# A change to a kernel

A Trainium2 kernel in raw Bass for eight cores. Each change is traced through the code before it is run; then its result is given, and at the end why.

## The inputs

From the reference program:

~~~python
D_MODEL = 1024
BATCH = 16
SEQ = 2048
DEPTH = 2
HEAD_DIM = 64
ROPE_THETA = 10000.0
BLOCK = 128
NORM_EPS = 1e-6
NEG_INF = -1e30
DA_HEADS = D_MODEL // (2 * HEAD_DIM)
DA_QK = DA_HEADS * 2 * HEAD_DIM
DA_V = DA_HEADS * 2 * HEAD_DIM
WINDOW = 128
SW_HEADS = D_MODEL // HEAD_DIM
SW_KV_HEADS = 4
SW_GROUP = SW_HEADS // SW_KV_HEADS
FFN_HIDDEN = ((8 * D_MODEL // 3 + 255) // 256) * 256
N_A = DEPTH // 2
N_B = DEPTH - N_A
def setup_inputs(seed: int = 0) -> dict:
    key = jax.random.key(seed)
    ks = jax.random.split(key, 24)
    f32 = jnp.float32
    def w(k, shape, fan_in):
        return jax.random.normal(k, shape, f32) * (fan_in ** -0.5)
    def gain(k, shape):
        return 1.0 + 0.02 * jax.random.normal(k, shape, f32)
    x = jax.random.normal(ks[0], (BATCH, SEQ, D_MODEL), f32)
    offset = jax.random.randint(ks[1], (BATCH, 1), 0, 4096, dtype=jnp.int32)
    positions = jnp.arange(SEQ, dtype=jnp.int32)[None, :] + offset
    return {
        'x': x,
        'positions': positions,
        'attn_norm': gain(ks[2], (DEPTH, D_MODEL)),
        'ffn_norm': gain(ks[3], (DEPTH, D_MODEL)),
        'w_gate_up': w(ks[4], (DEPTH, D_MODEL, 2 * FFN_HIDDEN), D_MODEL),
        'w_down': w(ks[5], (DEPTH, FFN_HIDDEN, D_MODEL), FFN_HIDDEN),
        'da_w_qkv': w(ks[6], (N_A, D_MODEL, 2 * DA_QK + DA_V), D_MODEL),
        'da_q_norm': gain(ks[7], (N_A, 2, HEAD_DIM)),
        'da_k_norm': gain(ks[8], (N_A, 2, HEAD_DIM)),
        'da_lambda': 0.1 * jax.random.normal(ks[9], (N_A, 4, HEAD_DIM), f32),
        'da_subln': gain(ks[10], (N_A, 2 * HEAD_DIM)),
        'da_w_o': w(ks[11], (N_A, DA_V, D_MODEL), DA_V),
        'kv_norm': gain(ks[12], (D_MODEL,)),
        'w_kv': w(ks[13], (D_MODEL, 2 * SW_KV_HEADS * HEAD_DIM), D_MODEL),
        'k_norm': gain(ks[14], (HEAD_DIM,)),
        'sw_w_q': w(ks[15], (N_B, D_MODEL, SW_HEADS * HEAD_DIM), D_MODEL),
        'sw_q_norm': gain(ks[16], (N_B, HEAD_DIM)),
        'sw_sinks': 0.5 * jax.random.normal(ks[17], (N_B, SW_HEADS), f32),
        'sw_w_o': w(ks[18], (N_B, SW_HEADS * HEAD_DIM, D_MODEL), SW_HEADS * HEAD_DIM),
    }
~~~

## The kernel

This version passes the check below. Parts that the changes do not touch are left out, as marked.

~~~python
import math
from contextlib import ExitStack
import numpy as np
import concourse.bass as bass
import concourse.mybir as mybir
from concourse.bass_utils import run_bass_kernel_spmd
F32 = mybir.dt.float32
BF16 = mybir.dt.bfloat16
I32 = mybir.dt.int32
ALU = mybir.AluOpType
AF = mybir.ActivationFunctionType
AX = mybir.AxisListType
D = 1024
S_LEN = 2048
NSEQ = 2
T = 512
NST = 4
NMT = S_LEN // T
NT = NSEQ * NMT
HID = 2816
NHC = 22
NDN = 11
# ... lines 23 to 29 stand in the diff
P_QN0, P_KN0, P_SUB, P_KN1, P_QN1 = 40, 41, 42, 43, 44
P_SINK = 45
P_LAM = 61
P_INVF = 61 + 256
NPC = P_INVF + 1
C_ID, C_MCUR, C_MPREV, C_BONES, C_OMEAN, C_RPERM = 0, 128, 256, 384, 512, 640
NCC = 768
SLABS = ["qk%d" % n for n in range(8)] + ["v0_%d_%d" % (hf, q) for hf in range(2) for q in range(2)]
# ... lines 38 to 40 left out
NSLAB = len(SLABS)
SLAB_ID = {s: i for i, s in enumerate(SLABS)}
def layers(s):
    return s < NT, s >= 1
def job_order(s):
    l0, l1 = layers(s)
    a = [(0, j) for j in range(16)] if l0 else []
# ... lines 48 to 58 stand in the diff
    l0, l1 = layers(s)
    return (4 if l1 else 0) + (8 if l0 else 0)
VB = [sum(n_values(q) for q in range(s)) for s in range(NT + 2)]
def swa_units(mt):
    units = []
    for st in range(NST):
# ... lines 65 to 72 left out
def prob_bases():
    bw, ba, n = [], [], 0
    for s in range(NT + 1):
        l0, l1 = layers(s)
# ... lines 77 to 82 left out
def norm_order():
    order = [(0, 0)]
    for s in range(NT + 1):
        l0, l1 = layers(s)
        order += [(3, s - 1)] if l1 else []
        if l0:
# ... lines 89 to 101 stand in the diff
    out, i, j, ca, cb = [], 0, 0, 0.0, 0.0
    while i < len(a) or j < len(b):
        if j == len(b) or (i < len(a) and ca / ta <= cb / tb):
            ca += cost(a[i])
            out.append(a[i])
            i += 1
        else:
            cb += cost(b[j])
            out.append(b[j])
# ... lines 111 to 135 stand in the diff
        for k in range(nu + 1):
            if k < nu:
                units.append(("sS", k))
            if k > 0:
                units.append(("sAV", k - 1))
    return out + weave(units, vals) + ([("halo",)] if l1 else [])
def x_items(s):
    l0, l1 = layers(s)
# ... lines 144 to 168 left out
def y_items(s):
    l0, l1 = layers(s)
# ... lines 171 to 216 left out
for _c in range(8):
    PROLOGUE += [("sq", 0, _c), ("ss", 0, _c)]
PROLOGUE += [("rst", 0)] + [("nm", 0, c) for c in range(8)]
ITEMS = [z_items(s) + x_items(s) + y_items(s) for s in range(NT + 1)]
def item_slabs(s, it):
    kind = it[0]
    if kind == "raw":
# ... lines 224 to 230 stand in the diff
        return ["gu%s_%d" % (kind[1], it[1])]
    if kind in ("dn0", "dn1"):
        b = it[1] * NHC + it[2] * 11
        return ["%s_%d" % (kind, k) for k in range(b // 16, (b + 10) // 16 + 1)]
    return []
def load_order():
    order = []
    for s in range(NT + 1):
        seen = set()
        for it in ITEMS[s]:
            for name in item_slabs(s, it):
                if name not in seen:
                    seen.add(name)
                    order.append((s, name))
    return order
# ... lines 246 to 256 stand in the diff
    dr = {}
    dr["x"] = nc.dram_tensor("x", [NT, 128, 8, T], F32, kind="ExternalInput").ap()
    dr["pos"] = nc.dram_tensor("pos", [NSEQ, S_LEN], I32, kind="ExternalInput").ap()
    dr["w"] = nc.dram_tensor("w", [NSLAB, 128, 2048], F32, kind="ExternalInput").ap()
    dr["params"] = nc.dram_tensor("params", [128, NPC], F32, kind="ExternalInput").ap()
    dr["consts"] = nc.dram_tensor("consts", [128, NCC], F32, kind="ExternalInput").ap()
    out_d = nc.dram_tensor("out", [NT, 128, 8, T], F32, kind="ExternalOutput").ap()
    wscr = nc.dram_tensor("wscr", [NSLAB, 128, 2048], BF16).ap()
    def sb(name, shape, dt):
        return es.enter_context(nc.sbuf_tensor(name, shape, dt))
    def sem(name):
        return es.enter_context(nc.semaphore(name))
    KT0 = sb("KT0", [128, 8, S_LEN], BF16)
    V0 = sb("V0", [128, 16, 8, 130], BF16)
    xb = sb("xb", [128, NX, T], F32)
    hA = sb("hA", [128, 8, T], BF16)
    hB = sb("hB", [128, 8, T], BF16)
    hC = sb("hC", [128, 8, T], BF16)
    ob = sb("ob", [128, NST, D], BF16)
    hid = sb("hid", [128, NHC, T], BF16)
    K1T = sb("K1T", [128, 2, 640], BF16)
    V1 = sb("V1", [128, 5, 4, 66], BF16)
    ring = [sb("ring%d" % i, [128, 2048], BF16) for i in range(NRING)]
# ... lines 280 to 282 left out
    sqj = [sb("sqj%d" % i, [128, T], BF16) for i in range(2)]
    qnb = [sb("qnb%d" % i, [128, T], BF16) for i in range(3)]
    gate = [sb("gate%d" % i, [128, T], F32) for i in range(2)]
    rj = gate
    t1 = [sb("t1_%d" % i, [128, T], F32) for i in range(2)]
# ... lines 288 to 292 left out
    rn = sb("rn", [128, T], F32)
# ... lines 294 to 298 left out
    prm = sb("prm", [128, NPC], F32)
    epsb = sb("epsb", [128, 1], F32)
    eps128 = sb("eps128", [128, 1], F32)
    lam2 = sb("lam2", [128, 2], F32)
    neglam = sb("neglam", [128, 1], F32)
# ... lines 304 to 316 stand in the diff
    p_g = [sem("p_g0"), sem("p_g1")]
    p_u = [sem("p_u0"), sem("p_u1")]
# ... lines 319 to 325 stand in the diff
    d_h = [sem("d_h%d" % k) for k in range(4)]
# ... lines 327 to 335 stand in the diff
        return cbf[:, off:off + n]
    def slab_view(n, stride):
        return ring[n % NRING][:].rearrange("p (kc n) -> p kc n", n=stride)
    def xc(t, c):
        return xb[:, (8 * t + c) % NX, :]
    def x_loads(t, c):
        return sum(1 for q in range(t + 1) for k in range(8) if (8 * q + k) % NX == (8 * t + c) % NX)
    def x_ready(t, c):
        return x_in[(8 * t + c) % NX], 16 * x_loads(t, c)
# ... lines 345 to 350 stand in the diff
        if name.startswith("qk"):
            return p_raw, JB[s] + JOBS[s].index((0, 2 * int(name[2:]) + 1)) + 1
        if name == "k1":
            return p_raw, JB[s] + JOBS[s].index((1, 1)) + 1
        if name.startswith("q1"):
            return p_raw, JB[s] + JOBS[s].index((1, 2 * int(name[3:]) + 3)) + 1
        if name.startswith("v0"):
            return p_v, VB[s] + (4 if l1 else 0) + 4 * int(name[3]) + 4
        if name == "v1":
            return p_v, VB[s] + 4
        l, k = int(name[2]), int(name[4:])
        t = s - l
        if name.startswith("wo"):
            return p_wo[l], 8 * t + 2 * k + 2
        if name.startswith("gu"):
            return p_u[l], NHC * t + k + 1
        if k == NDN - 1:
            return p_dn[l], 8 * t + 8
        return p_dsl[l], 10 * t + k + 1
    def rope_done(n):
        return (d_rope, (n + 1) // 2), (g_rope, n // 2)
    def rope_row(s, k):
# ... lines 373 to 376 left out
        return K1T[:, j, 128:640] if j < 2 else q1T[:, j - 2, :]
    def halo_count(t):
        return 2 * (t - t // NMT)
    def pe_program(pe):
        arrived = set()
        def weights(s, name):
# ... lines 383 to 389 stand in the diff
            for kc in kcs:
                if h_in:
                    pe.wait_ge(h_in[0], h_in[1] + kc + 1)
                mm = pe.matmul(bank(b), lhsT=sv[:, kc, colo:colo + 128], rhs=act[:, kc, :], start=(kc == 0), stop=(kc == 7))
            return mm
        def stats(t, k, c):
            n = 8 * NORD[(k, t)] + c
            pe.wait_ge(a_sq, n + 1)
            if k == 0 and c == 0 and t >= 2:
# ... lines 399 to 460 stand in the diff
            sa = bank(5).rearrange("p (a b) -> p a b", a=4)
            sc = bank(6).rearrange("p (a b) -> p a b", a=4)
            mask = cc(moff).unsqueeze(1).to_broadcast([128, 4, 128])
            pe.matmul(sa, lhsT=K1T[0:64, g, kc0:kc0 + 128], rhs=q1T[0:64, 4 * g:4 * g + 4, st * 128:(st + 1) * 128], start=True, stop=False)
            pe.matmul(sc, lhsT=K1T[64:128, g, kc0:kc0 + 128], rhs=q1T[64:128, 4 * g:4 * g + 4, st * 128:(st + 1) * 128],
                      start=True, stop=False, tile_position=(64, 0))
            pe.matmul(sa, lhsT=cc(C_ID), rhs=mask, start=False, stop=True)
            pe.matmul(sc, lhsT=cc(C_ID), rhs=mask, start=False, stop=True).then_inc(p_sc, 1)
        def window_values(s, ui):
            step = PBW[s] + ui
            st, g, first, last, kc0, vblk, moff = swa_units((s - 1) % NMT)[ui]
            pt = PT[step % 3]
# ... lines 473 to 478 stand in the diff
                    b, q = divmod(hd, 6)
                    if first and q == 0 and 4 * (s - 1) + st > 0:
                        pe.wait_ge(d_ob1, 3 * (4 * (s - 1) + st - 1) + b + 1)
                    p0 = half * 512 + i * 128
                    mm = pe.matmul(bank(2 + b, q * 68, 65), lhsT=pt[:, p0:p0 + 128], rhs=V1[:, vblk, 2 * g + half, 0:65],
                                   start=first and q == 0, stop=last, skip_group_check=True)
            mm.then_inc(p_av, 1)
        def scores(u, k):
# ... lines 487 to 490 left out
            N = (NST - st0) * 128
# ... lines 492 to 495 left out
            if step > 0:
                pe.wait_ge(a_p, step)
            pe.matmul(bank(5, 0, N), lhsT=KT0[0:64, h, j * 128:(j + 1) * 128], rhs=hC[0:64, h, st0 * 128:T], start=True, stop=not diag)
            mm = pe.matmul(bank(6, 0, N), lhsT=KT0[64:128, h, j * 128:(j + 1) * 128], rhs=hC[64:128, h, st0 * 128:T],
                           start=True, stop=not diag, tile_position=(64, 0))
            if diag:
                pe.matmul(bank(5, 0, 128), lhsT=cc(C_ID), rhs=cc(C_MCUR), start=False, stop=True)
                mm = pe.matmul(bank(6, 0, 128), lhsT=cc(C_ID), rhs=cc(C_MCUR), start=False, stop=True)
            mm.then_inc(p_sc, 1)
        def attend(u, k):
# ... lines 506 to 508 left out
            st0 = max(0, j - 4 * mt)
            pt = PT[step % 3]
# ... lines 511 to 516 stand in the diff
                if j == 0 and h > 0:
                    pe.wait_ge(d_av, 3 * (8 * u + h - 1) + b + 1)
                groups = [(st, b) for st in range(st0, 3)] if b < 2 else [(3, 0), (3, 1)]
                for st, c in groups:
                    p0 = c * 512 + (st - st0) * 128
                    q = st if b < 2 else c
                    mm = pe.matmul(bank(2 + b, q * 129, 129), lhsT=pt[:, p0:p0 + 128], rhs=V0[:, j, h, 0:129],
                                   start=(j == 0 and q == 0), stop=(j == 4 * mt + st), skip_group_check=True)
            mm.then_inc(p_av, 1)
        def transposes(t, l, st):
# ... lines 527 to 529 left out
            else:
                pe.wait_ge(d_ob1, 12 * t + 3 * st + 3)
                b = st % 2
                if st < 2:
                    pe.wait_ge(a_v, VB[t + 2])
            if st >= 2:
                pe.wait_ge(a_tr[l], 4 * t + st - 1)
            pb = bank(b).bitcast(BF16)
            for c in range(8):
                mm = pe.transpose(out=pb[:, c * 128:(c + 1) * 128], in_=ob[:, st, c * 128:(c + 1) * 128], identity=cc(C_ID))
            mm.then_inc(p_tr[l], 1)
        def out_proj(s, l, o, kcs):
# ... lines 542 to 546 left out
            mm = project(s, "wo%d_%d" % (l, o // 2), (o % 2) * 128, hB, (2 if l == 0 else 0) + o % 2, kcs)
            if kcs[-1] == 7:
                mm.then_inc(p_wo[l], 1)
        def gate_up0(u, i, up):
# ... lines 551 to 558 left out
            mm = project(u, "gu0_%d" % i, 128 * up, hC, 4 + 2 * (i % 2) + up, h_in=(d_h[1], 8 * u) if i == 0 and not up else None)
            mm.then_inc(p_u[0] if up else p_g[0], 1)
        def gate_up1(s, i, up, half):
# ... lines 562 to 568 left out
            mm = project(s, "gu1_%d" % i, 128 * up, hA, (0, 1, 7)[q % 3], range(4 * half, 4 * half + 4),
                         h_in=(d_h[3], 8 * t) if q == 0 else None)
            if half:
                mm.then_inc(p_u[1] if up else p_g[1], 1)
        def down(s, l, o, half):
            t = s - l
            if half == 0:
# ... lines 576 to 579 left out
                else:
                    pe.wait_ge(d_res[l], 16 * t + 8 + o - 1)
            for kc in range(11 * half, 11 * half + 11):
# ... lines 583 to 586 left out
                mm = pe.matmul(bank((2 + o % 2, (7, 0)[o % 2])[l]), lhsT=slab_view(n, 128)[:, i, :], rhs=hid[:, kc, :],
                               start=(kc == 0), stop=(kc == NHC - 1))
                if i == 15 and k < NDN - 1:
                    mm.then_inc(p_dsl[l], 1)
            if half:
                mm.then_inc(p_dn[l], 1)
# ... lines 593 to 605 stand in the diff
                window_values(s, it[1])
            elif kind == "S":
                scores(s, it[1])
            elif kind == "AV":
# ... lines 610 to 628 left out
        for it in PROLOGUE:
# ... lines 630 to 640 left out
    def act_program(act):
        def square(t, k, c):
            n = 8 * NORD[(k, t)] + c
            if k == 0:
                if c < 4:
                    act.wait_ge(*x_ready(t, c))
                    src = xc(t, c)
                else:
                    act.wait_ge(st_in[c - 4], 16 * (t + 1))
                    src = stage[c - 4][:]
            else:
                l = 0 if k < 3 else 1
                act.wait_ge(d_res[l], 16 * t + (8 if k == 2 else 0) + c + 1)
                src = xc(t, c)
            if n >= 2:
                act.wait_ge(p_ss, n - 1)
            act.activation(out=sqn[n % 2][:], in_=src, func=AF.Square).then_inc(a_sq, 1)
        def recip_root(t, k):
# ... lines 659 to 678 stand in the diff
            v = i + (4 if l0 and s >= 1 else 0)
            b = (7, 0, 1)[v % 3]
            act.wait_ge(p_v, VB[s] + v + 1)
            if l0:
                j, hf = 4 * (s % NMT) + i % 4, i // 4
                act.activation(out=V0[:, j, 4 * hf:4 * hf + 4, 0:128], in_=bank(b).rearrange("p (h e) -> p h e", h=4), func=AF.Copy).then_inc(a_v, 1)
            else:
                if i == 0 and (s - 1) % NMT > 0:
                    act.wait_ge(g_halo, halo_count(s - 1))
                act.activation(out=V1[:, 1 + i, :, 0:64], in_=bank(b, 0, 256).rearrange("p (g d) -> p g d", g=4), func=AF.Copy).then_inc(a_v, 1)
        def probs(step, N):
# ... lines 690 to 692 left out
            act.activation(out=PT[step % 3][:].rearrange("p (c n) -> p c n", c=2)[:, :, 0:N],
                           in_=ps[:, 5 * 512:7 * 512].rearrange("p (c n) -> p c n", c=2)[:, :, 0:N], func=AF.Exp, scale=0.125).then_inc(a_p, 1)
# ... lines 695 to 701 left out
        def transposed(t, l, st):
            act.wait_ge(p_tr[l], 4 * t + st + 1)
            dst = hB[:, :, st * 128:(st + 1) * 128]
            src = bank((5 if l == 0 else 0) + st % 2).bitcast(BF16).rearrange("p (c t) -> p c t", c=8)
            if l == 0:
                act.activation(out=dst, in_=src, func=AF.Copy, scale=subg[:, 0:1]).then_inc(a_tr[0], 1)
            else:
                act.activation(out=dst, in_=src, func=AF.Copy).then_inc(a_tr[1], 1)
        def gate0(u, i):
# ... lines 711 to 714 left out
            act.activation(out=gate[i % 2][:], in_=bank(4 + 2 * (i % 2)), func=AF.Silu).then_inc(a_sg[0], 1)
        def gate1(t, i):
# ... lines 717 to 720 left out
            act.activation(out=gate[i % 2][:], in_=bank((0, 1, 7)[(2 * i) % 3]), func=AF.Tanh, scale=0.5).then_inc(a_sg[1], 1)
        def table(t, k):
            if k == 9 or k == 17:
# ... lines 724 to 734 stand in the diff
            elif it[0] == "sq":
                square(0, 0, it[2])
            elif it[0] == "rst":
                recip_root(0, 0)
        for s in range(NT + 1):
            zs = len(z_items(s))
            for n, it in enumerate(ITEMS[s]):
                kind = it[0]
                if kind in ("sq", "rst"):
                    t = {0: s + 1, 1: s, 2: s - 1 if n < zs else s, 3: s - 1}[it[1]]
                    if kind == "sq":
# ... lines 746 to 756 stand in the diff
                elif kind == "S":
                    h, j = att_steps(s)[it[1]]
                    probs(PBA[s] + it[1], (NST - max(0, j - 4 * (s % NMT))) * 128)
# ... lines 760 to 763 left out
                elif kind == "t0":
                    transposed(s, 0, it[1])
                elif kind == "g0":
                    gate0(s, it[1])
                elif kind == "g1" and it[2] == 1:
# ... lines 769 to 774 stand in the diff
            ta, tb, ti = t1[0], t2[0], t1[1][:].bitcast(I32)
            if k == 0:
# ... lines 777 to 780 left out
            if k == 1:
                dve.tensor_scalar(out=ta[:], in0=ta[:], scalar1=prm[:, P_INVF:P_INVF + 1], scalar2=float(1.0 / (2 * np.pi)),
                                  op0=ALU.mult, op1=ALU.mult).then_inc(d_tab, 1)
                return
            q, i = divmod(k - 2, 8)
            dst = (sinT if q == 0 else cosT)[t % 2]
# ... lines 787 to 792 left out
            elif i == 2:
                dve.tensor_copy(out=dst[:], in_=ti).then_inc(d_tab, 1)
            elif i == 3 or i == 5:
                dve.tensor_tensor(out=tb[:], in0=tb[:], in1=dst[:], op=ALU.subtract).then_inc(d_tab, 1)
            elif i == 4:
                dve.tensor_single_scalar(out=dst[:], in_=tb[:], scalar=0.5, op=ALU.is_gt).then_inc(d_tab, 1)
            elif i == 6:
                dve.tensor_single_scalar(out=dst[:], in_=tb[:], scalar=-0.5, op=ALU.is_lt).then_inc(d_tab, 1)
# ... lines 801 to 816 stand in the diff
            n = JB[s] + k
            l, j = JOBS[s][k]
            gcol = (P_QN0 if j < 8 else P_KN0) if l == 0 else (P_KN1 if j < 2 else P_QN1)
            dve.wait_ge(a_qrs, n + 1)
# ... lines 821 to 827 stand in the diff
            l, j = JOBS[s][k]
            dve.wait_ge(p_rot, n + 1)
            if n >= 2:
                dve.wait_ge(*((g_rope, n // 2) if n % 2 else (d_rope, n // 2)))
            dve.tensor_tensor(out=t2[n % 2][:], in0=bank(5 + n % 2), in1=sinT[(s - l) % 2][:], op=ALU.mult).then_inc(d_t2, 1)
            if n % 2 == 0:
# ... lines 834 to 836 left out
                dve.wait_ge(d_t2, n + 1)
                dve.tensor_tensor(out=rope_row(s, k), in0=t1[n % 2][:], in1=t2[n % 2][:], op=ALU.add).then_inc(d_rope, 1)
        def window_out(t, st, b):
# ... lines 840 to 849 left out
            dst = ob[:, st, 6 * b * 64:(6 * b + nh) * 64].rearrange("p (h d) -> p h d", h=nh)
            dve.tensor_tensor(out=dst, in0=ov[:, :, 0:64], in1=dn[:, 0:nh].unsqueeze(2).to_broadcast([128, nh, 64]),
                              op=ALU.mult).then_inc(d_ob1, 1)
        def window_values(s, ui):
            st, g, first, last = swa_units((s - 1) % NMT)[ui][:4]
# ... lines 855 to 892 left out
        def tail(u, k):
# ... lines 894 to 897 left out
            for i in range(2):
                n = 2 * m + i
                h = 2 * k + i
                dve.tensor_tensor(out=ob[:, :, h * 128:(h + 1) * 128], in0=eo[n % 3],
                                  in1=ssq[m % 2][:, i, :].unsqueeze(2).to_broadcast([128, 4, 128]), op=ALU.mult).then_inc(d_ob, 1)
        def residual(t, l, part, o):
# ... lines 904 to 907 left out
            dve.tensor_tensor(out=xc(t, o), in0=xc(t, o), in1=bank(b), op=ALU.add).then_inc(d_res[l], 1)
        def gate1(t, i):
            n = NHC * t + i
            dve.wait_ge(a_sg[1], n + 1)
            dve.scalar_tensor_tensor(out=gate[i % 2][:], in0=gate[i % 2][:], scalar=1.0, in1=bank((0, 1, 7)[(2 * i) % 3]),
                                     op0=ALU.add, op1=ALU.mult).then_inc(d_sg1, 1)
        def up1(t, i):
            n = NHC * t + i
            dve.wait_ge(p_u[1], n + 1)
            dve.wait_ge(d_sg1, n + 1)
            dve.scalar_tensor_tensor(out=hid[:, i, :], in0=gate[i % 2][:], scalar=0.5, in1=bank((0, 1, 7)[(2 * i + 1) % 3]),
                                     op0=ALU.mult, op1=ALU.mult).then_inc(d_hid[1], 1)
        def up0(u, i):
            n = NHC * u + i
# ... lines 922 to 927 stand in the diff
        dve.wait_ge(d_par, 1)
        dve.tensor_reduce(out=lam2[:], in_=lamw, axis=AX.X, op=ALU.add).then_inc(d_par, 1)
        dve.wait_ge(a_par, 1)
        dve.tensor_tensor(out=neglam[:], in0=lam2[:, 1:2], in1=lam2[:, 0:1], op=ALU.subtract).then_inc(d_par, 1)
        dve.wait_ge(d_par, 3)
        dve.tensor_scalar(out=neglam[:], in0=neglam[:], scalar1=-LAMBDA_INIT, scalar2=None, op0=ALU.add).then_inc(d_par, 1)
        dve.tensor_scalar(out=subg[:], in0=prm[:, P_SUB:P_SUB + 1], scalar1=(1.0 - LAMBDA_INIT) * math.sqrt(128.0), scalar2=None,
# ... lines 935 to 947 stand in the diff
                elif kind == "bon":
                    if it[1] == 0:
                        dve.wait_ge(a_sin, 2 * min(s + 1, NT))
                    job_norm(s, it[1])
                elif kind == "rot":
# ... lines 953 to 970 left out
                    up1(s - 1, it[1])
                elif kind == "u0":
# ... lines 973 to 985 stand in the diff
            pool.wait_ge(d_qn, n + 1)
            if n >= 2:
                pool.wait_ge(*((g_rope, n // 2) if n % 2 else (d_rope, n // 2)))
            pool.tensor_tensor(out=t1[n % 2][:], in0=qnb[n % 3][:], in1=cosT[(s - l) % 2][:], op=ALU.mult).then_inc(g_t1, 1)
        def job_sum(s, k):
            n = JB[s] + k
            if n % 2:
                pool.wait_ge(d_t2, n + 1)
                pool.wait_ge(g_t1, n + 1)
                pool.tensor_tensor(out=rope_row(s, k), in0=t1[n % 2][:], in1=t2[n % 2][:], op=ALU.add).then_inc(g_rope, 1)
# ... lines 996 to 1000 left out
        def x_in_place(t, c):
            if x_free(t, c):
                pool.wait_ge(*x_free(t, c))
            pool.dma_start(out=xc(t, c), in_=dr["x"][t][:, c, :]).then_inc(x_in[(8 * t + c) % NX], 16)
        def x_staged(t, i):
            pool.wait_ge(d_tab, 18 * (t + 1))
            pool.wait_ge(a_sin, 2 * (t + 1))
            pool.dma_start(out=stage[i][:], in_=dr["x"][t][:, 4 + i, :]).then_inc(st_in[i], 16)
        def positions(t):
# ... lines 1010 to 1012 left out
            ti = t1[1][:].bitcast(I32)
            pool.dma_start(out=ti, in_=dr["pos"][q:q + 1, m * T:(m + 1) * T].partition_broadcast(128)).then_inc(pos_in, 16)
        def store(t, o):
            pool.wait_ge(d_res[1], 16 * t + 8 + o + 1)
            pool.dma_start(out=out_d[t][:, o, :], in_=xc(t, o)).then_inc(x_out[(8 * t + o) % NX], 16)
# ... lines 1018 to 1044 stand in the diff
                        job_cos(s, 0)
                    job_sum(s, it[1])
                    if it[1] + 1 < len(JOBS[s]):
# ... lines 1048 to 1058 left out
                elif kind == "xo":
                    store(s - 1, it[1])
        for i in range(NX):
# ... lines 1062 to 1075 stand in the diff
    dve_program(nc.vector)
    pool_program(nc.gpsimd)
    sp_program(nc.sync)
    es.close()
    return nc
def host_pack(inputs):
    f = np.float32
    prm = np.zeros((128, NPC), f)
# ... lines 1084 to 1093 left out
    prm[:, P_KN1] = np.tile(np.asarray(inputs["k_norm"], f), 2)
    prm[:, P_QN1] = np.tile(np.asarray(inputs["sw_q_norm"], f)[0], 2)
# ... lines 1096 to 1098 left out
    prm[:, P_INVF] = np.tile(inv, 4)
# ... lines 1100 to 1140 left out
def kernel(**inputs):
# ... lines 1142 to 1146 left out
    prm, c = host_pack(inputs)
# ... lines 1148 to 1161 left out
~~~

## The check

Each version is built for the chip and then run in the instruction-level simulator with its race detector on. The run must end, and the outputs must be finite and agree with the reference within bounds. A version can fail by a data race, a semaphore race, a deadlock, NaN or inf, wrong values, a read of memory that it has not written, or a refusal by the build. The simulator fills memory that was never written with NaN and refuses most reads of bytes that still belong to an earlier tile.

## Change 1, to the kernel above

~~~diff
--- before.py
+++ after.py
@@ -23,7 +23,7 @@
 EPS = 1e-6
 NRING = 5
 NX = 12
-CAST_AHEAD = 12
+NSTG = 4
 LAMBDA_INIT = 0.8 - 0.6 * math.exp(-0.3 * 0)
 NEG = -30000.0
 P_AN0, P_AN1, P_FN0, P_FN1, P_KVN = 0, 8, 16, 24, 32
@@ -48,11 +48,10 @@
     b = [(1, j) for j in range(10)] if l1 else []
     if not (l0 and l1):
         return a + b
-    out, a = a[:7], a[7:]
-    for i in range(10):
-        out.append(b[i])
-        out += a[i:i + 1]
-    return out
+    out, a = a[:5] + b[:2] + a[5:6], a[6:]
+    for i in range(4):
+        out += b[2 * i + 2:2 * i + 4] + a[i:i + 1]
+    return out + a[4:]
 JOBS = [job_order(s) for s in range(NT + 1)]
 JB = [sum(len(j) for j in JOBS[:s]) for s in range(NT + 2)]
 def n_values(s):
@@ -89,13 +88,13 @@
             order += [(1, s)] + ([(0, s + 1)] if s + 1 < NT else []) + [(2, s)]
     return {k: i for i, k in enumerate(order)}
 NORD = norm_order()
-COST = {"raw": 1.73, "bon": 0.22, "rot": 0.22, "sS": 0.65, "sAV": 0.54, "S": 0.22, "AV": 0.54, "t1": 0.35, "t0": 0.35, "ss": 0.22,
+COST = {"raw": 0.87, "bon": 0.22, "rot": 0.22, "sS": 0.65, "sAV": 0.54, "S": 0.22, "AV": 0.54, "t1": 0.35, "t0": 0.35, "ss": 0.22,
         "wo1": 0.87, "g1": 0.87, "u1": 0.87, "wo0": 1.73, "dn1": 2.4, "dn0": 2.4, "g0": 1.73, "u0": 1.73}
 def cost(it):
     if it[0] == "gap":
         return it[1]
     if it[0] == "vv":
-        return 1.73 if it[1] else 0.87
+        return 0.87
     return COST.get(it[0], 0.0)
 def weave(a, b):
     ta, tb = sum(map(cost, a)) or 1.0, sum(map(cost, b)) or 1.0
@@ -111,25 +110,33 @@
             j += 1
     return [it for it in out if it[0] != "gap"]
 def norm_items(k, done_with_sums):
-    return done_with_sums + [("rst", k)] + [("nm", k, c) for c in range(16 if k == 2 else 8)]
+    return done_with_sums + [("rst", k)] + [("nm", k, c) for c in range(8)]
 def z_items(s):
     l0, l1 = layers(s)
     n = len(JOBS[s])
-    vals = ([("vv", 0, st) for st in range(NST)] if l1 else []) + ([("vv", 1, v) for v in range(8)] if l0 else [])
+    vals = ([("vv", 0, st, 0) for st in range(NST)] if l1 else []) + ([("vv", 1, v, hf) for v in range(8) for hf in range(2)] if l0 else [])
     out = []
+    chunks = [("nm", 2, c) for c in range(8)]
     if l1 and not l0:
-        out += norm_items(2, [("ss", 2, 7)])
+        out += [("ss", 2, 7), ("rst", 2)] + chunks
     for k in range(n + 3):
         if k < n:
-            out.append(("raw", k))
-        if k == 0 and l0 and l1:
-            out += norm_items(2, [("ss", 2, 7)])
+            out.append(("raw", k, 0))
         if 0 <= k - 1 < n:
             out.append(("bon", k - 1))
+        if k < n:
+            out.append(("raw", k, 1))
+        if l0 and l1:
+            if k == 0:
+                out += [("ss", 2, 7), ("rst", 2)]
+            if 1 <= k < 5:
+                out += chunks[2 * k - 2:2 * k]
         if k >= n and vals:
             out.append(vals.pop(0))
         if 0 <= k - 3 < n:
             out.append(("rot", k - 3))
+        if k >= n and vals:
+            out.append(vals.pop(0))
     units = []
     if l1:
         nu = len(swa_units((s - 1) % NMT))
@@ -224,7 +231,7 @@
         l, j = JOBS[s][it[1]]
         return ["qk%d" % (j // 2)] if l == 0 else ["k1"] if j < 2 else ["q1_%d" % ((j - 2) // 2)]
     if kind == "vv":
-        return ["v1"] if it[1] == 0 else ["v0_%d_%d" % (it[2] // 4, q) for q in range(2)]
+        return ["v1"] if it[1] == 0 else ["v0_%d_%d" % (it[2] // 4, it[3])]
     if kind in ("wo0", "wo1"):
         return ["%s_%d" % (kind, it[1] // 2)]
     if kind in ("g0", "u0", "g1", "u1"):
@@ -246,11 +253,26 @@
 LOADS = load_order()
 LOAD_ID = {k: n for n, k in enumerate(LOADS)}
 CASTS = [name for s, name in LOADS if (s == 0) or (s == 1 and name in SLABS[SLAB_ID["k1"]:])]
-CAST_GROUPS = [1] * 4 + [2] * 4 + [4] * 20
-CAST_GROUP = {}
-for _g, _n in enumerate(CAST_GROUPS):
-    for _k in range(_n):
-        CAST_GROUP[CASTS[len(CAST_GROUP)]] = _g
+CAST_ID = {name: m for m, name in enumerate(CASTS)}
+FIRST_L1 = SLAB_ID["k1"]
+def is_cast(n):
+    s, name = LOADS[n]
+    return s == (0 if SLAB_ID[name] < FIRST_L1 else 1)
+def cast_places():
+    last = {}
+    for s in range(2):
+        for i, it in enumerate(ITEMS[s]):
+            for name in item_slabs(s, it):
+                last[LOAD_ID[(s, name)]] = (s, i)
+    places, at = {}, (0, 0)
+    for n in range(NRING, len(LOADS)):
+        if is_cast(n):
+            at = max(at, last[n - NRING])
+            places.setdefault(at, []).append(n)
+    return places
+CAST_AT = cast_places()
+SLAB_GAIN = {"k1": P_KVN, "v1": P_KVN}
+SLAB_GAIN.update(("q1_%d" % n, P_AN1) for n in range(4))
 def build_program():
     nc = bass.Bass("TRN2", target_bir_lowering=False)
     es = ExitStack()
@@ -304,13 +326,17 @@
     subg = sb("subg", [128, 1], F32)
     ps = es.enter_context(nc.psum_tensor("ps", [128, 8 * 512], F32))
     lamw = rn[:, 0:128].rearrange("p (a d) -> p a d", a=2)
-    q1T, hK = hid[:, 0:8, :], hid[:, 8:16, :]
+    q1T = hid[:, 0:8, :]
+    wst = [KT0[:, 4 * i:4 * i + 4, 1024:2048].bitcast(F32) for i in range(2)]
+    wst += [V0[:, 8 + 4 * i:12 + 4 * i, :, :].rearrange("p a b c -> p (a b c)")[:, 0:4096].bitcast(F32).rearrange("p (a n) -> p a n", a=4)
+            for i in range(2)]
     cbf_in, prm_in, pos_in = sem("cbf_in"), sem("prm_in"), sem("pos_in")
     x_in = [sem("x_in%d" % i) for i in range(NX)]
     x_out = [sem("x_out%d" % i) for i in range(NX)]
     st_in = [sem("st_in%d" % i) for i in range(4)]
     ring_in = [sem("ring_in%d" % i) for i in range(NRING)]
-    w_cast = [sem("w_cast%d" % i) for i in range(len(CAST_GROUPS))]
+    ring_out = [sem("ring_out%d" % i) for i in range(NRING)]
+    w_in = [sem("w_in%d" % i) for i in range(NSTG)]
     p_ss, p_raw, p_bon, p_rot, p_v, p_sc, p_av = sem("p_ss"), sem("p_raw"), sem("p_bon"), sem("p_rot"), sem("p_v"), sem("p_sc"), sem("p_av")
     p_tr = [sem("p_tr0"), sem("p_tr1")]
     p_wo = [sem("p_wo0"), sem("p_wo1")]
@@ -319,7 +345,7 @@
     p_dn = [sem("p_dn0"), sem("p_dn1")]
     p_dsl = [sem("p_dsl0"), sem("p_dsl1")]
     a_sin, a_sq, a_ln, a_rst, a_qsq, a_qln, a_qrs = sem("a_sin"), sem("a_sq"), sem("a_ln"), sem("a_rst"), sem("a_qsq"), sem("a_qln"), sem("a_qrs")
-    a_v, a_p, a_oln, a_ors, a_par = sem("a_v"), sem("a_p"), sem("a_oln"), sem("a_ors"), sem("a_par")
+    a_v, a_p, a_oln, a_ors, a_par, a_cw = sem("a_v"), sem("a_p"), sem("a_oln"), sem("a_ors"), sem("a_par"), sem("a_cw")
     a_tr = [sem("a_tr0"), sem("a_tr1")]
     a_sg = [sem("a_sg0"), sem("a_sg1")]
     d_par, d_tab, d_qn, d_t2, d_rope = sem("d_par"), sem("d_tab"), sem("d_qn"), sem("d_t2"), sem("d_rope")
@@ -327,9 +353,10 @@
     d_res = [sem("d_res0"), sem("d_res1")]
     d_rc, d_av, d_eo, d_sq, d_ssq, d_ob, d_ob1, d_den = (sem("d_rc"), sem("d_av"), sem("d_eo"), sem("d_sq"), sem("d_ssq"), sem("d_ob"),
                                                          sem("d_ob1"), sem("d_den"))
-    d_sg1, d_ha = sem("d_sg1"), sem("d_ha")
+    d_sg1, d_cw = sem("d_sg1"), sem("d_cw")
     d_hid = [sem("d_hid0"), sem("d_hid1")]
     g_init, g_t1, g_rope, g_halo = sem("g_init"), sem("g_t1"), sem("g_rope"), sem("g_halo")
+    RAW = (0, 1, 2, 4)
     def bank(b, c0=0, n=512):
         return ps[:, b * 512 + c0: b * 512 + c0 + n]
     def cc(off, n=128):
@@ -345,6 +372,14 @@
     def x_free(t, c):
         n = x_loads(t, c) - 1
         return (x_out[(8 * t + c) % NX], 16 * n) if n else None
+    plain, stored, in_value, out_value = [0] * NRING, [0] * NRING, {}, {}
+    for _n in range(len(LOADS)):
+        if is_cast(_n):
+            stored[_n % NRING] += 16
+            out_value[_n] = stored[_n % NRING]
+        else:
+            plain[_n % NRING] += 16
+            in_value[_n] = plain[_n % NRING]
     def freed(n):
         s, name = LOADS[n]
         l1 = s >= 1
@@ -383,7 +418,11 @@
             n = LOAD_ID[(s, name)]
             if n not in arrived:
                 arrived.add(n)
-                pe.wait_ge(ring_in[n % NRING], 16 * (n // NRING + 1))
+                if is_cast(n):
+                    pe.wait_ge(a_cw, CAST_ID[name] + 1)
+                    pe.wait_ge(d_cw, CAST_ID[name] + 1)
+                else:
+                    pe.wait_ge(ring_in[n % NRING], in_value[n])
             return n
         def project(s, name, colo, act, b, kcs=range(8), h_in=None):
             sv = slab_view(weights(s, name), 256)
@@ -399,62 +438,70 @@
                 pe.wait_ge(d_res[1], 16 * (t - 1))
             b = {0: 0, 1: 4, 2: 7, 3: 7}[k]
             pe.matmul(bank(b), lhsT=cc(C_OMEAN), rhs=sqn[n % 2][:], start=(c == 0), stop=(c == 7)).then_inc(p_ss, 1)
-        def raw(s, k):
+        def raw(s, k, half):
             n = JB[s] + k
             l, j = JOBS[s][k]
-            if n >= 3:
-                pe.wait_ge(d_qn, n - 2)
-            if k < 3 and n % 3 == 2 and s > 0:
-                pe.wait_ge(d_res[0], 16 * s - 1)
+            b = RAW[n % 4]
+            if half == 0:
+                if n >= 4:
+                    pe.wait_ge(d_qn, n - 3)
+                if k < 4 and b == 2 and s > 0:
+                    pe.wait_ge(d_res[0], 16 * s - 1)
+                if k == 0 and l == 0:
+                    pe.wait_ge(d_h[0], 8 * (s + 1))
+            kcs = range(4 * half, 4 * half + 4)
             if l == 0:
-                if k == 0:
-                    pe.wait_ge(d_h[0], 8 * (s + 1))
-                mm = project(s, "qk%d" % (j // 2), (j % 2) * 128, hA, n % 3)
+                mm = project(s, "qk%d" % (j // 2), (j % 2) * 128, hA, b, kcs)
             elif j < 2:
-                mm = project(s, "k1", j * 128, hK, n % 3, h_in=(d_h[2], 8 * (s - 1)) if j == 0 else None)
+                mm = project(s, "k1", j * 128, hB, b, kcs, h_in=(d_h[2], 8 * (s - 1)) if j == 0 else None)
             else:
-                mm = project(s, "q1_%d" % ((j - 2) // 2), (j % 2) * 128, hB, n % 3, h_in=(d_ha, 8 * (s - 1)) if j == 2 else None)
-            mm.then_inc(p_raw, 1)
+                mm = project(s, "q1_%d" % ((j - 2) // 2), (j % 2) * 128, hB, b, kcs)
+            if half:
+                mm.then_inc(p_raw, 1)
         def bones(s, k):
             n = JB[s] + k
             pe.wait_ge(a_qsq, n + 1)
-            if n >= 2:
-                pe.wait_ge(a_qln, n - 1)
-            if k < 2 and n % 2 == 0 and s > 0:
+            if n >= 1:
+                pe.wait_ge(a_qln, n)
+            if k == 0 and s > 0:
                 pe.wait_ge(d_res[0], 16 * s)
-            pe.matmul(bank(3 + n % 2), lhsT=cc(C_BONES), rhs=sqj[n % 2][:], start=True, stop=True).then_inc(p_bon, 1)
+            pe.matmul(bank(3), lhsT=cc(C_BONES), rhs=sqj[n % 2][:], start=True, stop=True).then_inc(p_bon, 1)
         def rotate(s, k):
             n = JB[s] + k
             pe.wait_ge(d_qn, n + 1)
             if n >= 2:
                 pe.wait_ge(d_t2, n - 1)
             pe.matmul(bank(5 + n % 2), lhsT=cc(C_RPERM), rhs=qnb[n % 3][:], start=True, stop=True).then_inc(p_rot, 1)
-        def values(s, l0, i):
+        def values(s, l0, i, half):
             v = i + (4 if l0 and s >= 1 else 0)
             b = (7, 0, 1)[v % 3]
-            if v >= 3:
-                pe.wait_ge(a_v, VB[s] + v - 2)
-            elif v > 0:
-                last = max(n for n in range(JB[s], JB[s + 1]) if n % 3 == b)
-                pe.wait_ge(d_qn, last + 1)
+            if half == 0:
+                if v >= 3:
+                    pe.wait_ge(a_v, VB[s] + v - 2)
+                elif v > 0:
+                    last = max(n for n in range(JB[s], JB[s + 1]) if RAW[n % 4] == b)
+                    pe.wait_ge(d_qn, last + 1)
             if l0:
-                sv = [slab_view(weights(s, "v0_%d_%d" % (i // 4, q)), 512) for q in range(2)]
+                sv = slab_view(weights(s, "v0_%d_%d" % (i // 4, half)), 512)
                 st = i % 4
-                for kc in range(8):
-                    mm = pe.matmul(bank(b), lhsT=hA[:, kc, st * 128:(st + 1) * 128], rhs=sv[kc // 4][:, kc % 4, :],
-                                   start=(kc == 0), stop=(kc == 7))
+                for kc in range(4):
+                    mm = pe.matmul(bank(b), lhsT=hA[:, 4 * half + kc, st * 128:(st + 1) * 128], rhs=sv[:, kc, :],
+                                   start=(half == 0 and kc == 0), stop=(half == 1 and kc == 3))
+                if half:
+                    mm.then_inc(p_v, 1)
             else:
                 sv = slab_view(weights(s, "v1"), 256)
                 for kc in range(8):
-                    mm = pe.matmul(bank(b, 0, 256), lhsT=hK[:, kc, i * 128:(i + 1) * 128], rhs=sv[:, kc, 0:256],
+                    mm = pe.matmul(bank(b, 0, 256), lhsT=hB[:, kc, i * 128:(i + 1) * 128], rhs=sv[:, kc, 0:256],
                                    start=(kc == 0), stop=(kc == 7))
-            mm.then_inc(p_v, 1)
+                mm.then_inc(p_v, 1)
         def window_scores(s, ui):
             step = PBW[s] + ui
             st, g, first, last, kc0, vblk, moff = swa_units((s - 1) % NMT)[ui]
             if ui == 0:
-                for w in rope_done(JB[s + 1]):
+                for w in rope_done(JB[s] + max(JOBS[s].index((1, j)) for j in range(10)) + 1):
                     pe.wait_ge(*w)
+                pe.wait_ge(d_t2, JB[s + 1])
                 if (s - 1) % NMT > 0:
                     pe.wait_ge(g_halo, halo_count(s - 1))
             pe.wait_ge(a_p, step)
@@ -473,6 +520,7 @@
             pe.wait_ge(a_p, step + 1)
             if ui == 0:
                 pe.wait_ge(a_v, VB[s] + 4)
+                pe.wait_ge(d_qn, JB[s + 1])
             for half in range(2):
                 for i in range(4):
                     hd = 4 * (2 * g + half) + i
@@ -511,6 +559,8 @@
             pe.wait_ge(a_p, step + 1)
             if k == 0:
                 pe.wait_ge(a_v, VB[u + 1])
+                if u == 2:
+                    pe.wait_ge(g_init, 5)
                 if u > 0:
                     pe.wait_ge(d_ob1, 12 * u)
             for b in range(3):
@@ -593,13 +643,13 @@
         def do(s, it):
             kind = it[0]
             if kind == "raw":
-                raw(s, it[1])
+                raw(s, it[1], it[2])
             elif kind == "bon":
                 bones(s, it[1])
             elif kind == "rot":
                 rotate(s, it[1])
             elif kind == "vv":
-                values(s, it[1], it[2])
+                values(s, it[1], it[2], it[3])
             elif kind == "sS":
                 window_scores(s, it[1])
             elif kind == "sAV":
@@ -659,20 +709,18 @@
             m = NORD[(k, t)]
             b = {0: 0, 1: 4, 2: 7, 3: 7}[k]
             act.wait_ge(p_ss, 8 * m + 8)
-            if k == 3:
-                act.wait_ge(d_ha, 8 * (t + 1))
             act.activation(out=rn[:], in_=bank(b), func=AF.Ln, bias=epsb[:, 0:1], scale=1.0).then_inc(a_ln, 1)
             act.wait_ge(a_ln, m + 1)
             act.activation(out=rn[:], in_=rn[:], func=AF.Exp, scale=-0.5).then_inc(a_rst, 1)
         def job_square(n):
             act.wait_ge(p_raw, n + 1)
-            act.activation(out=sqj[n % 2][:], in_=bank(n % 3), func=AF.Square).then_inc(a_qsq, 1)
+            act.activation(out=sqj[n % 2][:], in_=bank(RAW[n % 4]), func=AF.Square).then_inc(a_qsq, 1)
         def job_root(n):
             r = rj[n % 2]
             act.wait_ge(p_bon, n + 1)
             if n >= 2:
                 act.wait_ge(d_qn, n - 1)
-            act.activation(out=r[:], in_=bank(3 + n % 2), func=AF.Ln, bias=epsb[:, 0:1], scale=1.0).then_inc(a_qln, 1)
+            act.activation(out=r[:], in_=bank(3), func=AF.Ln, bias=epsb[:, 0:1], scale=1.0).then_inc(a_qln, 1)
             act.wait_ge(a_qln, n + 1)
             act.activation(out=r[:], in_=r[:], func=AF.Exp, scale=-0.5).then_inc(a_qrs, 1)
         def values(s, l0, i):
@@ -724,11 +772,29 @@
                 act.wait_ge(d_tab, 18 * t + k + 1)
                 dst = sinT if k == 9 else cosT
                 act.activation(out=dst[t % 2][:], in_=t2[0][:], func=AF.Sin, scale=float(2 * np.pi)).then_inc(a_sin, 1)
+        def cast(n):
+            m, name = CAST_ID[LOADS[n][1]], LOADS[n][1]
+            act.wait_ge(w_in[m % NSTG], 16 * (m // NSTG + 1))
+            if n >= NRING:
+                act.wait_ge(*freed(n - NRING))
+                if is_cast(n - NRING):
+                    act.wait_ge(ring_out[n % NRING], out_value[n - NRING])
+            if name in SLAB_GAIN:
+                for kc in range(4):
+                    g = SLAB_GAIN[name] + kc
+                    last = act.activation(out=ring[n % NRING][:, kc * 256:kc * 256 + 256],
+                                          in_=wst[m % NSTG][:, kc // 2, kc % 2 * 256:kc % 2 * 256 + 256], func=AF.Copy, scale=prm[:, g:g + 1])
+                last.then_inc(a_cw, 1)
+            else:
+                act.activation(out=ring[n % NRING][:, 0:1024].rearrange("p (a n) -> p a n", a=2), in_=wst[m % NSTG][:, 0:2, :],
+                               func=AF.Copy).then_inc(a_cw, 1)
         act.wait_ge(d_par, 2)
         act.activation(out=lam2[:], in_=lam2[:], func=AF.Exp).then_inc(a_par, 1)
         act.activation(out=esink[:], in_=prm[:, P_SINK:P_SINK + 16], func=AF.Exp).then_inc(a_par, 1)
         act.wait_ge(g_init, 4)
         act.wait_ge(d_par, 5)
+        for n in range(NRING):
+            cast(n)
         for it in PROLOGUE:
             if it[0] == "tab":
                 table(0, it[1])
@@ -746,11 +812,11 @@
                         square(t, it[1], it[2])
                     else:
                         recip_root(t, it[1])
-                elif kind == "raw":
+                elif kind == "raw" and it[2] == 1:
                     job_square(JB[s] + it[1])
                 elif kind == "bon":
                     job_root(JB[s] + it[1])
-                elif kind == "vv":
+                elif kind == "vv" and it[1] == it[3]:
                     values(s, it[1], it[2])
                 elif kind == "sS":
                     probs(PBW[s] + it[1], 512)
@@ -769,6 +835,8 @@
                     gate1(s - 1, it[1])
                 elif kind == "tab":
                     table(s + 1, it[1])
+                for k in CAST_AT.get((s, n), ()):
+                    cast(k)
     def dve_program(dve):
         def table(t, k):
             n = 18 * t
@@ -801,16 +869,14 @@
             else:
                 dve.tensor_tensor(out=tb[:], in0=tb[:], in1=dst[:], op=ALU.add).then_inc(d_tab, 1)
         def norm(t, k, c):
-            if k == 2 and c >= 8:
-                c -= 8
-                dve.scalar_tensor_tensor(out=hB[:, c, :], in0=xc(t, c), scalar=prm[:, P_AN1 + c:P_AN1 + c + 1], in1=rn[:],
-                                         op0=ALU.mult, op1=ALU.mult).then_inc(d_ha, 1)
-                return
             if c == 0:
                 dve.wait_ge(a_rst, NORD[(k, t)] + 1)
-            gcol = {0: P_AN0, 1: P_FN0, 2: P_KVN, 3: P_FN1}[k]
-            dst = {0: hA, 1: hC, 2: hK, 3: hA}[k]
+            dst = {0: hA, 1: hC, 2: hB, 3: hA}[k]
             src = stage[c - 4][:] if k == 0 and c >= 4 else xc(t, c)
+            if k == 2:
+                dve.tensor_tensor(out=dst[:, c, :], in0=src, in1=rn[:], op=ALU.mult).then_inc(d_h[k], 1)
+                return
+            gcol = {0: P_AN0, 1: P_FN0, 3: P_FN1}[k]
             dve.scalar_tensor_tensor(out=dst[:, c, :], in0=src, scalar=prm[:, gcol + c:gcol + c + 1], in1=rn[:],
                                      op0=ALU.mult, op1=ALU.mult).then_inc(d_h[k], 1)
         def job_norm(s, k):
@@ -821,7 +887,7 @@
             if n >= 3:
                 dve.wait_ge(p_rot, n - 2)
                 dve.wait_ge(g_t1, n - 2)
-            dve.scalar_tensor_tensor(out=qnb[n % 3][:], in0=bank(n % 3), scalar=prm[:, gcol:gcol + 1], in1=rj[n % 2][:],
+            dve.scalar_tensor_tensor(out=qnb[n % 3][:], in0=bank(RAW[n % 4]), scalar=prm[:, gcol:gcol + 1], in1=rj[n % 2][:],
                                      op0=ALU.mult, op1=ALU.mult).then_inc(d_qn, 1)
         def job_rope(s, k):
             n = JB[s] + k
@@ -922,6 +988,21 @@
             dve.wait_ge(p_u[0], n + 1)
             dve.wait_ge(a_sg[0], n + 1)
             dve.tensor_tensor(out=hid[:, i, :], in0=gate[i % 2][:], in1=bank(5 + 2 * (i % 2)), op=ALU.mult).then_inc(d_hid[0], 1)
+        def cast(n):
+            m, name = CAST_ID[LOADS[n][1]], LOADS[n][1]
+            dve.wait_ge(w_in[m % NSTG], 16 * (m // NSTG + 1))
+            if n >= NRING:
+                dve.wait_ge(*freed(n - NRING))
+                if is_cast(n - NRING):
+                    dve.wait_ge(ring_out[n % NRING], out_value[n - NRING])
+            dst, src = ring[n % NRING][:, 1024:2048], wst[m % NSTG][:, 2:4, :]
+            if name in SLAB_GAIN:
+                g = SLAB_GAIN[name] + 4
+                dve.tensor_tensor(out=dst.rearrange("p (a k n) -> p a k n", a=2, k=2), in0=src.rearrange("p a (k n) -> p a k n", k=2),
+                                  in1=prm[:, g:g + 4].rearrange("p (a k) -> p a k", a=2).unsqueeze(3).to_broadcast([128, 2, 2, 256]),
+                                  op=ALU.mult).then_inc(d_cw, 1)
+            else:
+                dve.tensor_copy(out=dst.rearrange("p (a n) -> p a n", a=2), in_=src).then_inc(d_cw, 1)
         lamv = prm[:, P_LAM:P_LAM + 256].rearrange("p (a b d) -> p a b d", a=2, b=2)
         dve.wait_ge(prm_in, 16)
         dve.tensor_tensor(out=lamw, in0=lamv[:, :, 0, :], in1=lamv[:, :, 1, :], op=ALU.mult).then_inc(d_par, 1)
@@ -935,13 +1016,15 @@
                           op0=ALU.mult).then_inc(d_par, 1)
         dve.wait_ge(d_par, 4)
         dve.wait_ge(a_par, 2)
+        for n in range(NRING):
+            cast(n)
         for it in PROLOGUE:
             if it[0] == "tab":
                 table(0, it[1])
             elif it[0] == "nm":
                 norm(0, 0, it[2])
         for s in range(NT + 1):
-            for it in ITEMS[s]:
+            for n, it in enumerate(ITEMS[s]):
                 kind = it[0]
                 if kind == "nm":
                     norm({0: s + 1, 1: s, 2: s - 1, 3: s - 1}[it[1]], it[1], it[2])
@@ -973,13 +1056,9 @@
                     up0(s, it[1])
                 elif kind == "tab":
                     table(s + 1, it[1])
+                for k in CAST_AT.get((s, n), ()):
+                    cast(k)
     def pool_program(pool):
-        cast = [0]
-        def cast_weights(hi):
-            for k in range(cast[0], min(hi, NSLAB)):
-                name = CASTS[k]
-                pool.dma_start(out=wscr[SLAB_ID[name]], in_=dr["w"][SLAB_ID[name]]).then_inc(w_cast[CAST_GROUP[name]], 16)
-            cast[0] = max(cast[0], min(hi, NSLAB))
         def job_cos(s, k):
             n = JB[s] + k
             l, j = JOBS[s][k]
@@ -1018,27 +1097,22 @@
         pool.dma_start(out=cbf[:], in_=dr["consts"]).then_inc(cbf_in, 16)
         pool.memset(epsb[:], EPS).then_inc(g_init, 1)
         pool.memset(eps128[:], 128.0 * EPS).then_inc(g_init, 1)
-        pool.memset(V0[:, :, :, 128:130], 1.0).then_inc(g_init, 1)
+        pool.memset(V0[:, 0:8, :, 128:130], 1.0).then_inc(g_init, 1)
         pool.memset(V1[:, :, :, 64:66], 1.0).then_inc(g_init, 1)
         for it in PROLOGUE:
             if it[0] == "xl":
                 x_in_place(0, it[1])
             elif it[0] == "pos":
                 positions(0)
-                cast_weights(CAST_AHEAD)
             elif it[0] == "xs":
                 x_staged(0, it[1])
-        used = 0
         for s in range(NT + 1):
+            if s == 2:
+                pool.wait_ge(a_cw, NSLAB)
+                pool.wait_ge(d_cw, NSLAB)
+                pool.memset(V0[:, 8:16, :, 128:130], 1.0).then_inc(g_init, 1)
             for it in ITEMS[s]:
                 kind = it[0]
-                if s < 2 and used < NSLAB:
-                    for name in item_slabs(s, it):
-                        if used < NSLAB and name == CASTS[used]:
-                            if used > 0:
-                                pool.wait_ge(*freed(LOAD_ID[(0 if used <= SLAB_ID["k1"] else 1, CASTS[used - 1])]))
-                            used += 1
-                            cast_weights(used + CAST_AHEAD)
                 if kind == "rot":
                     if it[1] == 0:
                         pool.wait_ge(a_sin, 2 * min(s + 1, NT))
@@ -1062,14 +1136,31 @@
             pool.wait_ge(x_out[i], 16 * sum(1 for t in range(NT) for c in range(8) if (8 * t + c) % NX == i))
     def sp_program(sp):
         sp.dma_start(out=prm[:], in_=dr["params"]).then_inc(prm_in, 16)
+        def stage_weights(m):
+            if m < NSLAB:
+                if m >= NSTG:
+                    sp.wait_ge(a_cw, m - NSTG + 1)
+                    sp.wait_ge(d_cw, m - NSTG + 1)
+                sp.dma_start(out=wst[m % NSTG], in_=dr["w"][SLAB_ID[CASTS[m]]].rearrange("p (a n) -> p a n", a=4)).then_inc(w_in[m % NSTG], 16)
+        for m in range(NSTG):
+            stage_weights(m)
         seen = set()
         for n, (s, name) in enumerate(LOADS):
-            if n >= NRING:
-                sp.wait_ge(*freed(n - NRING))
+            if is_cast(n):
+                m = CAST_ID[name]
+                stage_weights(m + NSTG)
+                if m + NSTG >= NSLAB:
+                    sp.wait_ge(a_cw, m + 1)
+                    sp.wait_ge(d_cw, m + 1)
+                sp.dma_start(out=wscr[SLAB_ID[name]], in_=ring[n % NRING][:]).then_inc(ring_out[n % NRING], 16)
+                continue
+            sp.wait_ge(*freed(n - NRING))
+            if is_cast(n - NRING):
+                sp.wait_ge(ring_out[n % NRING], out_value[n - NRING])
             if name not in seen:
                 seen.add(name)
-                g = CAST_GROUP[name]
-                sp.wait_ge(w_cast[g], 16 * CAST_GROUPS[g])
+                first = next(k for k in range(n) if LOADS[k][1] == name)
+                sp.wait_ge(ring_out[first % NRING], out_value[first])
             sp.dma_start(out=ring[n % NRING][:], in_=wscr[SLAB_ID[name]]).then_inc(ring_in[n % NRING], 16)
     pe_program(nc.tensor)
     act_program(nc.scalar)
~~~

### Trace

1. Hunks in order.
- Constants: `CAST_AHEAD` becomes `NSTG = 4`.
- `job_order` is re-interleaved; costs change; `z_items` splits `raw` and layer-0 `vv` into halves and spreads `nm 2` over k = 1..4.
- `item_slabs` gives one v0 slab per half. `is_cast`, `cast_places` and `SLAB_GAIN` are new.
- `hK` goes. `wst` views alias KT0 columns 1024:2048 and V0 blocks 8:16. Semaphores `ring_out`, `w_in`, `a_cw`, `d_cw` arrive; `w_cast` and `d_ha` go.
- `RAW = (0,1,2,4)` gives raw banks; bones uses bank 3 only.
- PE waits change in `weights`, `raw`, `bones`, `values`, `window_scores`, `window_values`, `attend`.
- ACT and DVE gain `cast`; `norm` k = 2 drops its gain.
- Pool loses weight casts and memsets the ones of V0 blocks 8:16 only at s = 2. SP stages fp32 weights, stores casts to `wscr`, and loads plain slabs.

2. Jobs. At s = 1 the order is a0-4, b0, b1, a5, b2, b3, a6, b4, b5, a7, b6, b7, a8, b8, b9, a9, a10-15: 5+2+1, then 4 × 3, then 6 = 26, matching JB steps 16, 42, .... Job b0 sits at index 5. Chunks `nm 2` appear after raw k = 1..4, two each, so all eight precede raw(5) in item order; PE also waits `h_in[1] + kc + 1` on `d_h[2]`, which rises 8 per tile. Later q1 jobs follow on the same queue. Closed.

3. Raw banks. Job n reuses the bank of n-4; `pe.wait_ge(d_qn, n - 3)` proves job n-4's norm done, and that norm followed `a_qrs`, hence the square. At s = 2, n = 42 is bank 2, 43 bank 4, 44 bank 0, 45 bank 1. Bank 2 held layer-0 down o = 6, the 16s-1st residual: `d_res[0], 16 * s - 1`. Bank 3 held o = 7: bones at k = 0 waits 16s. Bank 4 held gate outputs; down reads `hid`, and `up0` writes it after `a_sg[0]`, though down's own wait is in left-out lines. Bank 0 may hold a layer-1 down output; the first raw waits `d_h[0]` (or `d_h[2]` at s = 8) from the DVE. Whether those norms come after the last layer-1 residual depends on x and y lists left out.

4. Single bones bank. bones(n) waits `a_qln, n`, so root n-1 has read bank 3. Order is raw(k,0), bon(k-1), raw(k,1): bon(k-1) needs square k-1, issued at raw(k-1,1). `sqj[n%2]` is rewritten after ACT's root n-1, which waited `p_bon` n. Closed.

5. Values. v = 1 and v = 2 take banks 0 and 1 and wait for the last raw job with that `RAW` bank. v ≥ 3 waits `a_v` for v-3. ACT runs `values` where `it[1] == it[3]`: (0,st,0) for layer 1, (1,v,1) for layer 0, each after the p_v increment. Window values use banks 2, 3 and 4, and bank 4 is now a raw bank; the added `d_qn, JB[s + 1]` covers it. Scores reuse rotate banks 5 and 6; the shortened rope wait is joined by `d_t2, JB[s + 1]`.

6. Staging bytes. KT0[:, 4i:4i+4, 1024:2048] as fp32 is [4, 512]. Four V0 blocks hold 4 × 8 × 130 = 4160 bf16, of which 4096 make 2048 fp32. At s = 0 and 1, K writes reach column 1023 and V blocks 7. Could tile 2 overwrite unread staging? Every entry of `CAST_AT` lies in s = 0 or 1, since `last` covers only those. DVE ropes at s = 2 follow `p_rot`, behind PE's waits on `d_cw`, and `a_qrs`, behind ACT's casts on a strict FIFO. Pool waits `a_cw` and `d_cw` at NSLAB. ACT's V0 writes follow `p_v`, whose PE chain waited on s = 2 `d_qn`. Ones at 128:130 in blocks 8:16 are memset only at s = 2, and PE waits `g_init, 5` at u = 2. Closed.

7. Stage slots. SP stages m after `a_cw` and `d_cw` reach m-3, so slot m%4 has been read by both halves; `w_in` is 16(m//4+1). For m = 4: SP handles load 0, waits 1 and 1, and stages slot 0; cast 4 waits 32. The store of load m follows that same wait or the explicit tail one. Each w_in has one DMA in flight, as the Trainium skill's DMA page demands.

8. Ring slots. A cast over slot n-5 waits `freed`, plus `ring_out` if n-5 was a cast; a plain load does likewise. `in_value` and `out_value` count separately per slot. PE waits both halves or `ring_in`. A first plain load waits for its store. The first five loads are all casts, so no negative index is used. Closed.

9. Could a cast's wait block ACT and DVE before PE can satisfy it? For qk, q1, gu and dn the freeing increment is in the slab's last item. v0_0_0 is different: its last item is (vv,1,3,0), but `p_v` rises at (vv,1,3,1). At s = 0 the remaining vals follow one another, and v0_0_1 (load 9) was cast after qk4. At s = 1 the load five after v0_0_0 should be wo1_1, so the cast sits after (vv,1,3,0), and the weave inserts window units before the second half.

10. The weave at s = 1, with 14 units if the left-out `swa_units` gives 2+4+4+4: unit total 16.66, values total 14 × 0.87. Six vals went in k = 26..28, leaving v1..v7 in halves. Each sS is 0.039 of the total, each sAV 0.032, each val 0.071. The sequence is sS0, v1h0, sS1, v1h1, sAV0, sS2, v2h0, sAV1, sS3, v2h1, sAV2, sS4, v3h0, sAV3, sS5, v3h1. PE between the halves needs probabilities of units 3 and 4, both emitted by ACT before v3h0. v7h0 to v7h1 holds sAV11 and sS13, which need units 11 and 12, already emitted. With 16 units v3's gap is sAV4, sS6, needing sS5, also earlier. No cycle.

11. SP behind casts. A cast waits at its place; later plain loads wait behind it. Its place is a last use of load n-5 or earlier cast places, where items need no load beyond n: at s = 1, v1 waits for qk4, last used by a9, when loads reach only q1_3. No cycle.

12. Gains and hB. k1, v1 and q1 slabs are 8 × 256; ACT scales kc 0..3 and DVE kc 4..7, with P_KVN or P_AN1, so unscaled hB serves both. The DVE operand spans three free dims, which fits the skill's three 3-D patterns for `tensor_tensor`. `prm` is loaded before either engine casts. hB is next written by ACT's t1 transposes, behind PE's reads through `p_tr`.

13. rn. The `d_ha` wait before k = 3 is gone; `p_ss` for k = 3 needs squares after `d_res[1]`, which the DVE issues after `nm 2`. Closed.

14. Weighing: no fault was followed to a failure. The riskiest new access is `wst` over KT0 and V0, closed by casts ending in s = 1 and `pool.wait_ge(a_cw, NSLAB)`; next is the v0 half-slab wait, closed by the weave order. The residue is in left-out lines. The forecast is a pass.

Verdict before the run: it passes the check (chance of passing: 80 in 100).

### Result

The version passed the check. It also gave the right result on a Trainium2 chip.

## Why change 1 passed

A near version failed with a data race:

~~~text
RaceCondition: Single-core race (core 0)
READ(ring1) without proper synchronization with prior op WRITE(ring1) which is Activation instruction #499, but this READ is only synchronized with Activation instructions through #498. The current op is SDMA packets on HWDGE queue of SP (qSPDynamicHW) engines 0,1,2,3,4,5,6,7,8,9,10,11,12,13,14,15 (#199 on engine 0).
Prior Instruction I-27454 : ACT Activation out=[dt.bfloat16@ring1_set:[[2048, 128], [1, 1024]]] in=[dt.float32@V0_set+4160:[[8320, 128], [1, 1024]], 0, 1, 0] func=ActivationFunctionType.Copy  update:S[a_cw]++1
[cut]
~~~

From that version to this one:

~~~diff
--- before.py
+++ after.py
@@ -265,8 +265,9 @@
             for name in item_slabs(s, it):
                 last[LOAD_ID[(s, name)]] = (s, i)
-    places = {}
+    places, at = {}, (0, 0)
     for n in range(NRING, len(LOADS)):
         if is_cast(n):
-            places.setdefault(last[n - NRING], []).append(n)
+            at = max(at, last[n - NRING])
+            places.setdefault(at, []).append(n)
     return places
 CAST_AT = cast_places()
~~~

The place most easily broken is the meaning of `a_cw` and `d_cw`. Each is one counter, yet SP stores load n after waiting for `m + 1`, with `m = CAST_ID[name]`, and PE waits for `CAST_ID[name] + 1`. That value proves cast m only if ACT and DVE execute casts in `CASTS` order. This rule comes from the code.

Slot reuse alone does not give that order, because a slab loaded earlier can be last used later. The near version placed each cast at `last[n - NRING]`, so a later cast could precede an earlier one on both engines. The line `at = max(at, last[n - NRING])` keeps places from going backwards. n is visited in ascending order, so casts sharing a place keep order too, and the slot is still free.

In the near version's message, ACT #499 is the ACT half of a gainless cast: a Copy of 1024 elements into `ring1`, from `V0_set+4160`, which is `wst[2]`. SP's only printed read of the ring is the store to `wscr`. It was ordered only through #498, one instruction short: the count was reached before that cast. The overtaking pair of slabs is not named; it likely lies where weight items interleave, in left-out lists.

The trace in hindsight. The forecast was right. Step 6 (staging bytes), step 8 (ring slots) and step 10 (no cycle in the weave) carried the pass. The real risk was missed: steps 7 and 8 read `a_cw` and `d_cw` values as proof of a particular cast without testing that casts run in `CASTS` order, and step 11 mentions "earlier cast places" only against deadlock. Step 3 (bank 0 after layer-1 down), step 9 ("should be wo1_1") and step 10 (`swa_units`) rested on left-out lines; the passing run in the simulator settles that these do not fail there, and the chip run gave the right values.

To carry over. When one counter stands for a numbered series of writes and each producer is moved to its own place in an engine's program, check that the places follow the numbering; a wait for m + 1 otherwise proves only that m + 1 producers ran.
